# Two-layer transformer trunk: SwiGLU feed-forwards around three-kind hybrid attention

A Trainium2 kernel in Tile, and a series of changes to it. Each change is traced through the code, then its result is given.

Each of the two layers runs `ffn`, `mix` and `ffn` on 512 tokens held with features on partitions, and most fp32 matmul operands are split into a high and a low half, so that as a rule three TensorE passes give one product. `mix` projects the input, then runs the head families `c`, `a` and `b`; `period` interleaves the scores of one head, the transposes and value products of the previous head, and a queue of projection generators. VectorE, ScalarE and GpSimd do splits, softmax, rotary and scaling, while the sync queue moves weights and parks intermediates in DRAM. All on-chip tiles come from tagged slots; PSUM has three `m`, two `s`, two `t` and one `o` bank, and `psum` picks a tag from a running counter `turn`. Tracked data dependencies and slot releases order the engines, and most of the `mix` matmuls and transposes are kept in program order on TensorE.

## The inputs

The reference program's inputs, by name, type and shape:

~~~text
x: float32 [1, 512, 1024]
positions: int32 [1, 512]
ffn1_norm: float32 [2, 1024]
ffn1_wg: float32 [2, 1024, 2816]
ffn1_wu: float32 [2, 1024, 2816]
ffn1_wd: float32 [2, 2816, 1024]
mix_norm: float32 [2, 1024]
w_in: float32 [2, 1024, 2290]
mla_q_norm: float32 [2, 192]
mla_kv_norm: float32 [2, 128]
mla_w_uq: float32 [2, 192, 576]
mla_w_ukv: float32 [2, 128, 768]
nsa_pe_k: float32 [2, 32, 64]
nsa_pe_v: float32 [2, 32, 64]
nsa_phi_k1: float32 [2, 2048, 64]
nsa_phi_k2: float32 [2, 64, 64]
nsa_phi_v1: float32 [2, 2048, 64]
nsa_phi_v2: float32 [2, 64, 64]
diff_lq1: float32 [2, 32]
diff_lk1: float32 [2, 32]
diff_lq2: float32 [2, 32]
diff_lk2: float32 [2, 32]
diff_sub_norm: float32 [2, 64]
w_out: float32 [2, 1024, 1024]
ffn2_norm: float32 [2, 1024]
ffn2_wg: float32 [2, 1024, 2816]
ffn2_wu: float32 [2, 1024, 2816]
ffn2_wd: float32 [2, 2816, 1024]
final_norm: float32 [1024]
~~~

## The kernel

This version passes the check below.

~~~python
import math
from itertools import islice
from contextlib import ExitStack
import concourse.bass as bass
import concourse.tile as tile
from concourse import mybir
from concourse._compat import with_exitstack
F32 = mybir.dt.float32
F32R = mybir.dt.float32r
BF16 = mybir.dt.bfloat16
I32 = mybir.dt.int32
AF = mybir.ActivationFunctionType
ALU = mybir.AluOpType
AX = mybir.AxisListType
P = 128
T = 512
NT = T // P
D = 1024
KD = D // P
DFF = 2816
KF = DFF // P
L = 2
EPS = 1e-6
NB = 17
WPAD = 2 * (T + 32)
A_SCALE = 96.0 ** -0.5
B_SCALE = 64.0 ** -0.5
C_SCALE = 32.0 ** -0.5
INV_A = [float.fromhex(v) for v in (
    "0x1.0000000000000p+0", "0x1.c2ef780000000p-2", "0x1.8d27600000000p-3", "0x1.5dc95a0000000p-4",
    "0x1.3411900000000p-5", "0x1.0f53860000000p-6", "0x1.ddee9e0000000p-8", "0x1.a4ee400000000p-9",
    "0x1.72ba420000000p-10", "0x1.46831a0000000p-11", "0x1.1f91f00000000p-12", "0x1.fa8b860000000p-14",
    "0x1.be21880000000p-15", "0x1.88ec200000000p-16", "0x1.5a0f4e0000000p-17", "0x1.30c94e0000000p-18")]
INV_B = [float.fromhex(v) for v in (
    "0x1.0000000000000p+0", "0x1.8d27600000000p-3", "0x1.3411900000000p-5", "0x1.ddee9e0000000p-8",
    "0x1.72ba420000000p-10", "0x1.1f91f00000000p-12", "0x1.be21880000000p-15", "0x1.5a0f4e0000000p-17")]
INV_C = [float.fromhex(v) for v in (
    "0x1.0000000000000p+0", "0x1.3411900000000p-5", "0x1.72ba420000000p-10", "0x1.be21880000000p-15")]
T_POS = [(0, 0), (1, 0), (2, 0), (1, 384)]
C_ID, C_ONE, C_BLK, C_MSK, C_CM, C_C01, C_FRQ, C_SGN, C_END = 0, 128, 256, 384, 512, 640, 768, 771, 774
@with_exitstack
def tile_hybrid_trunk(ctx: ExitStack, tc: tile.TileContext, I, out, dbg=None):
    nc = tc.nc
    pe, ve, sc, gp, sy = nc.tensor, nc.vector, nc.scalar, nc.gpsimd, nc.sync
    cp = ctx.enter_context(tc.tile_pool(name="cp", bufs=1))
    wp = ctx.enter_context(tc.tile_pool(name="wp", bufs=1))
    bp = ctx.enter_context(tc.tile_pool(name="bp", bufs=1))
    tp = ctx.enter_context(tc.tile_pool(name="tp", bufs=1))
    sp = ctx.enter_context(tc.tile_pool(name="sp", bufs=1))
    pp = ctx.enter_context(tc.tile_pool(name="pp", bufs=1, space=bass.MemoryType.PSUM))
    dp = ctx.enter_context(tc.tile_pool(name="dp", bufs=1, space=bass.MemoryType.DRAM))
    uid = [0]
    def nm(s):
        uid[0] += 1
        return f"{s}_{uid[0]}"
    BANKS = {"m": 3, "s": 2, "t": 2, "o": 1}
    ALL = "mstmstmo"
    turn = [0]
    def psum(tags, shape=(P, T)):
        turn[0] += 1
        tag = tags[turn[0] % len(tags)]
        return pp.tile(list(shape), F32, tag=tag, name=nm("ps" + tag), bufs=BANKS[tag])
    def btile(dt=F32R, shape=(P, 2, T)):
        return bp.tile(list(shape), dt, tag="b", name=nm("b"), bufs=NB)
    PAIRS = {"qk": 8, "pt": 4}
    def pair(tag, dt=F32R):
        return bp.tile([P, 2, T], dt, tag=tag, name=nm(tag), bufs=PAIRS[tag])
    def tmp(dt=F32, shape=(P, T)):
        return tp.tile(list(shape), dt, tag="t", name=nm("t"), bufs=6)
    def wide():
        return tp.tile([P, 1280], F32, tag="pn", name=nm("pn"), bufs=4)
    def two():
        w = wide()
        return w[:, 0:T], w[:, T:2 * T]
    def loaded(src):
        t = tp.tile([P, T], F32, tag="xin", name=nm("xin"), bufs=2)
        sy.dma_start(t, src)
        return t
    def small(shape, tag, dt=F32, bufs=2):
        return sp.tile(list(shape), dt, tag=tag, name=nm(tag), bufs=bufs)
    def f32(ap):
        return ap.bitcast(F32) if ap.dtype == F32R else ap
    def split(src, hi, lo, scale=None, eng=ve):
        if scale is None:
            sc.copy(hi, src)
            return eng.tensor_tensor(lo, src, f32(hi), op=ALU.subtract)
        sc.mul(hi, src, scale)
        return eng.scalar_tensor_tensor(lo, src, scale, f32(hi), op0=ALU.mult, op1=ALU.subtract)
    def weights(src, rows=P, cols=8 * P, eng=gp):
        raw = wp.tile([P, 8 * P], F32, tag="raw", name=nm("raw"), bufs=2)
        sy.dma_start(raw[:rows, :cols], src)
        hl = wp.tile([P, 2, WPAD], F32R, tag="whl", name=nm("whl"), bufs=3)
        split(raw[:rows, :cols], hl[:rows, 0, :cols], hl[:rows, 1, :cols], eng=eng)
        return hl
    def move(dst, src):
        return sy.dma_start(f32(dst), f32(src))
    PASS = ((0, 0), (0, 1), (1, 0))
    def mm3(ps, pairs, first=True, last=True):
        n = len(pairs)
        for k, (w, x) in enumerate(pairs):
            for j, (a, b) in enumerate(PASS):
                pe.matmul(ps, w(a), x(b), start=first and k == 0 and j == 0, stop=last and k == n - 1 and j == 2)
    def rsqrt(ps, mul, r):
        ms, y = tmp(), tmp()
        sc.activation(y, ps, AF.Ln, bias=epst, scale=mul)
        ve.tensor_scalar(ms, ps, mul, EPS, op0=ALU.mult, op1=ALU.add)
        sc.activation(y, y, AF.Exp, scale=-0.5)
        ve.scalar_tensor_tensor(r, y, -0.5, y, op0=ALU.mult, op1=ALU.mult)
        ve.tensor_tensor(r, r, ms, op=ALU.mult)
        ve.scalar_tensor_tensor(r, r, 1.5, y, op0=ALU.add, op1=ALU.mult)
        return r
    cst = cp.tile([P, C_END], F32, name="cst")
    sy.dma_start(cst, I["consts"])
    ident = cst[:, C_ID:C_ID + P]
    ones = cst[:, C_ONE:C_ONE + P]
    blk = cst[:, C_BLK:C_BLK + P]
    cmask = cst[:, C_CM:C_CM + P].rearrange("p (i c) -> p i c", i=NT)
    c01 = cst[:, C_C01:C_C01 + P].rearrange("p (i c) -> p i c", i=NT)
    idb = cp.tile([P, P], BF16, name="idb")
    mskb = cp.tile([P, P], BF16, name="mskb")
    gp.tensor_copy(idb, ident)
    gp.tensor_copy(mskb, cst[:, C_MSK:C_MSK + P])
    epst = cp.tile([P, 1], F32, name="epst")
    gp.memset(epst, EPS)
    gains = cp.tile([P, 3 * L + 1, KD], F32, name="gains")
    sy.dma_start(gains, I["gains"])
    xs = [I["xT"]]
    class Normed:
        def __init__(self, gi, final=False):
            self.gi, self.final, self.hl, self.acc = gi, final, [], None
            if xs[-1] is not I["xT"] or gi:
                xs.append(dp.tile([P, KD, T], F32, name=nm("xs")))
            self.keep = xs[-1]
        def take(self, m, x):
            if self.keep is not I["xT"] and not self.final:
                sy.dma_start(self.keep[:, m], x)
            g = gains[:, self.gi, m:m + 1]
            if self.final:
                if m % 2 == 0:
                    self.pair = btile(F32)
                gp.tensor_scalar(self.pair[:, m % 2], x, g, None, op0=ALU.mult)
                self.hl.append(self.pair[:, m % 2])
            else:
                t = btile()
                split(x, t[:, 0], t[:, 1], g)
                self.hl.append(t)
            sq = tmp()
            sc.activation(sq, x, AF.Square)
            if self.acc is not None:
                gp.tensor_tensor(sq, sq, self.acc, op=ALU.add)
            self.acc = sq
        def total(self, product, tags="o"):
            self.sum = psum(tags)
            product(self.sum, ones, self.acc, start=True, stop=True)
    tabs = dp.tile([3, 2, P, T], F32, name="tabs")
    def rotary():
        pos_i = tmp(I32)
        sy.dma_start(pos_i, I["positions"].broadcast_to([P, T]))
        pos = tmp()
        ve.tensor_copy(pos, pos_i)
        c1 = 6.28125
        c2 = float.fromhex("0x1.fb4p-10")
        c3 = 2 * math.pi - c1 - c2
        for g in range(3):
            n, r = two()
            ve.tensor_scalar(r, pos, cst[:, C_FRQ + g:C_FRQ + g + 1], None, op0=ALU.mult)
            ve.tensor_scalar(n, r, 1.0 / (2 * math.pi), 12582912.0, op0=ALU.mult, op1=ALU.add)
            ve.tensor_scalar(n, n, -12582912.0, None, op0=ALU.add)
            for c in (c1, c2, c3):
                ve.scalar_tensor_tensor(r, n, -c, r, op0=ALU.mult, op1=ALU.add)
            ve.tensor_scalar(r, r, 3.1415925, -3.1415925, op0=ALU.min, op1=ALU.max)
            s, h = two()
            sc.activation(s, r, AF.Sin)
            sc.activation(h, r, AF.Sin, scale=0.5)
            ve.tensor_scalar(s, s, cst[:, C_SGN + g:C_SGN + g + 1], None, op0=ALU.mult)
            ve.tensor_tensor(h, h, h, op=ALU.mult)
            ve.tensor_scalar(h, h, -2.0, 1.0, op0=ALU.mult, op1=ALU.add)
            sy.dma_start(tabs[g, 0], h)
            sy.dma_start(tabs[g, 1], s)
    last_silu = [None]
    def ffn(l, xn, wgu, wd, nxt, hook=None):
        rs = None
        hs = []
        for f in range(KF):
            if f == 4 and hook:
                hook()
            pss = []
            for j in range(2):
                w = weights(wgu[l, f, j], eng=ve)
                pj = psum(ALL)
                mm3(pj, [((lambda a, k=k: w[:, a, k * P:(k + 1) * P]), (lambda b, k=k: xn.hl[k][:, b])) for k in range(KD)])
                pss.append(pj)
            if rs is None:
                xn.total(pe.matmul, ALL)
                rs = rsqrt(xn.sum, 1.0 / D, small([P, T], "rstd"))
            g, u = two()
            ve.tensor_tensor(g, pss[0], rs, op=ALU.mult)
            last_silu[0] = sc.activation(g, g, AF.Silu)
            ve.tensor_tensor(u, pss[1], rs, op=ALU.mult)
            gp.tensor_tensor(u, u, g, op=ALU.mult)
            ht = pair("qk") if f < 8 else pair("pt") if f < 12 else btile()
            split(u, ht[:, 0], ht[:, 1])
            hs.append(ht)
        for m in range(KD):
            py = psum(ALL)
            for c0 in range(0, KF, 8):
                n = min(8, KF - c0)
                w = weights(wd[l, m, :, c0 * P:(c0 + n) * P], cols=n * P, eng=ve)
                mm3(py, [((lambda a, k=k: w[:, a, k * P:(k + 1) * P]),
                          (lambda b, k=k: hs[c0 + k][:, b])) for k in range(n)],
                    first=c0 == 0, last=c0 + n == KF)
            x = loaded(xn.keep[:, m])
            xo = tmp()
            ve.scalar_tensor_tensor(xo, py, 0.5, x, op0=ALU.mult, op1=ALU.add)
            nxt.take(m, xo)
    SWAP16 = [(i + 16) % 32 for i in range(32)]
    SWAP8 = [i + 8 if i < 8 else i - 8 if i < 16 else i for i in range(32)]
    SWAP4 = [i + 4 if i < 4 else i - 4 if i < 8 else i for i in range(32)]
    def rope(src, cos, sin, swap, r0=0, r1=P, eng=gp):
        t, sw = tmp()[r0:r1], tmp()[r0:r1]
        ve.stream_shuffle(sw, src, swap)
        ve.tensor_tensor(t, src, cos[r0:r1], op=ALU.mult)
        eng.tensor_tensor(sw, sw, sin[r0:r1], op=ALU.mult)
        eng.tensor_tensor(t, t, sw, op=ALU.add)
        return t
    def tables(g, by):
        t = btile(F32)
        for j in range(2):
            gp.tensor_tensor(t[:, j], loaded(tabs[g, j]), by, op=ALU.mult)
        return t[:, 0], t[:, 1]
    def mm(*args, **kw):
        return tc.keep_in_program_order(pe.matmul(*args, **kw))
    def mm3y(ps, pairs):
        n = len(pairs)
        for k, (w, x) in enumerate(pairs):
            for j, (a, b) in enumerate(PASS):
                mm(ps, w(a), x(b), start=k == j == 0, stop=k == n - 1 and j == 2)
                yield
    def turn_tile(dst, src, idn):
        return tc.keep_in_program_order(pe.transpose(dst, src, idn))
    def scores(passes, out):
        w = wide()
        pn = [w[:, 0:128], w[:, 128:384], w[:, 384:768], w[:, 768:1280]]
        sm = small([P, NT], "sm", bufs=4)
        for i in range(NT):
            n = (i + 1) * P
            ps = psum("s")
            for j, (q, k) in enumerate(passes):
                mm(ps[:, :n], q[:, i * P:n], k[:, :n], start=j == 0, stop=False)
            mm(ps[:, n - P:n], idb, mskb, start=False, stop=True)
            nmx = small([P, 1], "nmx", bufs=8)
            ve.reduce_max(nmx, ps[:, :n], axis=AX.X, negate=True)
            sc.activation(pn[i], ps[:, :n], AF.Exp, bias=nmx, accum_out=sm[:, i:i + 1])
            if i == NT - 1:
                out += [pn, sm]
            yield
    def turned(pn, pt):
        for b in range(3):
            bank = psum("t")
            for j in range(NT):
                bb, c = T_POS[j]
                if bb != b:
                    continue
                for i in range(j, NT):
                    o = c + (i - j) * P
                    turn_tile(bank[:, o:o + P], pn[i][:, j * P:(j + 1) * P], ident)
            n = 2 * P if b == 2 else T
            t = pair("pt") if b < 2 else tp.tile([P, 2, 2 * P], F32R, tag="pt2", name=nm("pt2"), bufs=2)
            split(bank[:, :n], t[:, 0, :n], t[:, 1, :n])
            pt.append(t)
            yield
    def weigh(po, pt, v, first, last):
        for j in range(NT):
            b, c = T_POS[j]
            ph, pl = (pt[b][:, k, c:c + T - j * P] for k in range(2))
            mm(po[:, j * P:], v[:, j], ph, start=first and j == 0, stop=False, skip_group_check=True)
            mm(po[:64, j * P:], v[:, j, 0:64], pl, start=False, stop=last and j == NT - 1, skip_group_check=True)
            if j == 0:
                yield
        yield
    def fold(po, dst):
        sc.copy(dst, po[64:128])
        ve.tensor_tensor(dst, po[0:64], dst, op=ALU.add)
    def scale_rows(pn, f):
        for i in range(NT):
            if i < 2:
                sc.mul(pn[i], pn[i], f[:, i:i + 1])
            else:
                ve.tensor_scalar(pn[i], pn[i], f[:, i:i + 1], None, op0=ALU.mult)
    def period(front, back, items, order):
        n = sum(k for k, _ in items)
        queue = [g for _, g in items]
        done, dots = 0, 0
        def work(upto):
            nonlocal done
            while queue and done < upto:
                if next(queue[0], queue) is queue:
                    queue.pop(0)
                else:
                    done += 1
        total = order.count(".")
        for c in order:
            if c == ".":
                dots += 1
                work(n * dots / total)
            elif c == "f" and front:
                next(front, None)
            elif c == "b" and back:
                next(back, None)
        for g in (front, back):
            for _ in g or ():
                pass
        while queue:
            for _ in queue.pop(0):
                pass
    def mix(l, xn, nxt):
        xg = xn.hl
        with tc.issue_after(last_silu[0].ins):
            table_set = sc.preload_act_table_set("natural_log_exp_and_others")
        rs = []
        S = {}
        ot = [None] * 8
        def norm():
            xn.total(mm)
            with tc.issue_after(table_set.ins):
                rs.append(rsqrt(xn.sum, 1.0 / D, small([P, T], "rstd")))
        def norm_token():
            ps = psum("t")
            for i in range(NT):
                turn_tile(ps[:, i * 32:(i + 1) * 32], rs[0][:32, i * P:(i + 1) * P], ident[:32, :32])
            rn = small([P, NT], "rn")
            ve.tensor_copy(rn, ps[:, :P].rearrange("p (i c) -> p i c", i=NT)[:, :, 0])
            rs.append(rn)
        def project(c, done, eng=gp):
            w = weights(I["w_in"][l, c], eng=eng)
            pj = psum("m")
            yield from mm3y(pj, [((lambda a, k=k: w[:, a, k * P:(k + 1) * P]), (lambda b, k=k: xg[k][:, b])) for k in range(KD)])
            done(pj)
        def project2(c0, c1):
            cs = []
            for c in (c0, c1):
                w = weights(I["w_in"][l, c], eng=ve)
                cs.append((c, w, psum("m")))
            for part in (range(KD - 1), range(KD - 1, KD)):
                for c, w, pj in cs:
                    for k in part:
                        for j, (a, b) in enumerate(PASS):
                            f = pe.matmul if c == c0 and k == j == 0 else mm
                            f(pj, w[:, a, k * P:(k + 1) * P], xg[k][:, b], start=k == j == 0, stop=k == KD - 1 and j == 2)
                    if c == c0 and part[0] == 0:
                        norm()
            for c, w, pj in cs:
                c_done(c, ve)(pj)
        def scaled(pj, by):
            t = tmp()
            ve.tensor_tensor(t, pj, by, op=ALU.mult)
            return t
        def halves(t, scale=None):
            hl = btile()
            n = t.shape[0]
            split(t, hl[:n, 0], hl[:n, 1], scale)
            return hl
        def park(t):
            d = dp.tile([P] + list(t.shape[1:]), F32, name=nm("park"))
            sy.dma_start(d, f32(t))
            return d
        def values(w2, key, eng=gp):
            w = [weights(w2[l, p], eng=eng) for p in range(2)]
            v = S[key] = [btile(shape=(P, NT, 2, P)) for _ in range(2)]
            for i in range(NT):
                if i % 2 == 0:
                    pj = psum("m")
                o = 2 * P * (i % 2)
                yield from mm3y(pj[:, o:o + 2 * P], [((lambda a, k=k: xg[k][:, a, i * P:(i + 1) * P]),
                                                      (lambda b, k=k: w[k // 4][:, b, k % 4 * 2 * P:(k % 4 + 1) * 2 * P])) for k in range(KD)])
                if i % 2:
                    for j in (i - 1, i):
                        for c in range(2):
                            src = pj[:, (j % 2 * 2 + c) * P:(j % 2 * 2 + c + 1) * P].rearrange("p (h d) -> p h d", h=2)
                            split(src, v[c][:, j, :, 0:64], v[c][:, j, :, 64:128], rs[1][:, j:j + 1])
        def gathered(po, n, s):
            if s == 0:
                S["of"] = tmp()
            fold(po, S["of"][64 * s:64 * s + 64])
            if s == 1:
                ot[n] = halves(S["of"])
        def c_init():
            S["tab"] = tables(2, rs[0])
            dl = small([P, 4, 32], "dl", bufs=1)
            sy.dma_start(dl, I["diff_l"][l:l + 1].broadcast_to([P, 4, 32]))
            dn = S["dn"] = small([P, 1], "dn")
            sy.dma_start(dn, I["sub_norm"][l])
            lam0 = 0.8 - 0.6 * math.exp(-0.3 * l)
            ve.tensor_tensor(dl[:, 0:2], dl[:, 0:2], dl[:, 2:4], op=ALU.mult)
            le = small([P, 2], "le")
            ve.reduce_sum(le, dl[:, 0:2], axis=AX.X)
            sc.activation(le, le, AF.Exp)
            nlam = S["nlam"] = small([P, 1], "nlam")
            ve.tensor_tensor(nlam, le[:, 1:2], le[:, 0:1], op=ALU.subtract)
            ve.tensor_scalar(nlam, nlam, -lam0, None, op0=ALU.add)
            ve.tensor_scalar(dn, dn, 1.0 - lam0, None, op0=ALU.mult)
        def c_done(c, eng=gp):
            def done(pj):
                if "tab" not in S:
                    c_init()
                S[c] = park(halves(rope(pj, *S["tab"], SWAP4, eng=eng), C_SCALE if c < 14 else None))
            return done
        def c_load(h):
            a, s = h // 2, h % 2
            qk = S["cqk", h] = [pair("qk"), pair("qk")]
            for c in range(2):
                src = S[12 + 2 * c + a][64 * s:64 * s + 64].rearrange("(m r) j n -> j r m n", m=2)
                for j in range(3):
                    move(qk[c][32 * j:32 * j + 32], src[PASS[j][1 - c]])
        def c_front(h):
            qk = S["cqk", h]
            pns = []
            for m in range(2):
                o = []
                yield from scores([(qk[0][:96, m], qk[1][:96, m])], o)
                ve.reciprocal(o[1], o[1])
                pns.append(o)
            (p1, s1), (p2, s2) = pns
            ve.tensor_scalar(s2, s2, S["nlam"], None, op0=ALU.mult)
            for j in range(NT):
                sc.mul(p2[j], p2[j], s2[:, j:j + 1])
                ve.scalar_tensor_tensor(p1[j], p1[j], s1[:, j:j + 1], p2[j], op0=ALU.mult, op1=ALU.add)
            S["c", h] = p1
        def c_back(h):
            a, s = h // 2, h % 2
            pt = []
            yield from turned(S["c", h], pt)
            po = psum("o")
            yield from weigh(po, pt, S["cv"][a][:, :, s], True, True)
            if s == 0:
                S["of"] = tmp()
            fold(po, S["of"][64 * s:64 * s + 64])
            if s == 1:
                q = S["csq"] = tmp()
                S["cof"] = S["of"]
                sc.activation(q, S["of"], AF.Square)
        def c_norm(a):
            pj = psum("t")
            mm(pj, blk, S["csq"], start=True, stop=True)
            of = S["cof"]
            ve.tensor_tensor(of, of, rsqrt(pj, 1.0 / 64, tmp()), op=ALU.mult)
            ot[a] = park(halves(of, S["dn"]))
            yield
        def a_query0(pj):
            mg = S["mg"]
            t = scaled(pj, rs[0])
            q = S["aq0"] = tmp()
            sc.activation(q, t, AF.Square)
            S["ca0"] = halves(t, mg[:, 0:1])
        def a_query1(pj):
            mg = S["mg"]
            t = S["at1"] = scaled(pj, rs[0])
            q = S["aq1"] = tmp()
            sc.activation(q[:64], t[:64], AF.Square)
            ca1 = S["ca1"] = halves(t[:64], mg[:64, 1:2])
            kp = rope(t[64:96], loaded(tabs[0, 0]), loaded(tabs[0, 1]), SWAP16, 64, 96)
            split(kp, ca1[64:96, 0], ca1[64:96, 1])
        def a_norm():
            pq = psum("t")
            mm(pq, ones, S["aq0"], start=True, stop=False)
            mm(pq, ones[:64], S["aq1"][:64], start=False, stop=True)
            rq = rsqrt(pq, 1.0 / 192, tmp())
            ta = S["ta"] = btile(F32)
            ve.tensor_scalar(ta[0:64, 0], rq[0:64], A_SCALE, None, op0=ALU.mult)
            for j in range(2):
                ve.scalar_tensor_tensor(ta[64:96, j], loaded(tabs[0, j])[64:96], A_SCALE, rq[64:96], op0=ALU.mult, op1=ALU.mult)
            yield
            gps = psum("t")
            for i in range(NT):
                turn_tile(gps[:, i * 32:(i + 1) * 32], S["at1"][96:128, i * P:(i + 1) * P], ident[96:128, 96:128])
            gate = S["gate"] = small([P, NT, 32], "gate", bufs=1)
            gf = gate.rearrange("p i c -> p (i c)")
            sc.activation(gf, gps[:, :P], AF.Exp, scale=-1.0)
            ve.tensor_scalar(gf, gf, 1.0, None, op0=ALU.add)
            ve.reciprocal(gf, gf)
            yield
        def a_latent0(pj):
            mg = S["mg"] = small([P, 3], "mg")
            sy.dma_start(mg, I["mla_g"][l])
            t = S["at2"] = scaled(pj, rs[0])
            q = S["aq2"] = tmp()
            sc.activation(q, t, AF.Square)
        def a_latent1():
            t = S["at2"]
            pk = psum("t")
            mm(pk, ones, S["aq2"], start=True, stop=True)
            rk = rsqrt(pk, 1.0 / P, tmp())
            ve.scalar_tensor_tensor(t, t, S["mg"][:, 2:3], rk, op0=ALU.mult, op1=ALU.mult)
            S["ca2"] = halves(t)
            yield
        def a_values(a):
            ca2 = S["ca2"]
            w = S["wa", a] = weights(I["w_a"][l, a], cols=640)
            pj = psum("m")
            for i in range(NT):
                yield from mm3y(pj[:, i * P:(i + 1) * P], [((lambda b: ca2[:, b, i * P:(i + 1) * P]), (lambda c: w[:, c, 384:512]))])
            v = S["av", a] = bp.tile([P, NT, 2, P], F32R, tag="qk", name=nm("qk"), bufs=PAIRS["qk"])
            p4 = pj.rearrange("p (i h d) -> p i h d", i=NT, h=2)
            split(p4, v[:, :, :, 0:64], v[:, :, :, 64:128])
        def a_keys(a):
            ca1, ca2, w = S["ca1"], S["ca2"], S["wa", a]
            pk = psum("m")
            yield from mm3y(pk, [((lambda c: w[:, c, 512:640]), (lambda b: ca2[:, b]))])
            for j in range(2):
                k = S["ak", 2 * a + j] = pair("qk")
                split(pk[64 * j:64 * j + 64], k[0:64, 0], k[0:64, 1])
                move(k[64:96], ca1[64:96])
        def a_query(h):
            a, s = h // 2, h % 2
            w, ca0, ca1, ta = S["wa", a], S["ca0"], S["ca1"], S["ta"]
            q = S["aq", h] = pair("qk")
            pj = psum("m")
            yield from mm3y(pj[:96], [((lambda c: w[:, c, 96 * s:96 * s + 96]), (lambda b: ca0[:, b])),
                                      ((lambda c: w[:64, c, 192 + 96 * s:192 + 96 * s + 96]), (lambda b: ca1[:64, b]))])
            t, sw = tmp(), tmp()
            ve.tensor_tensor(t[:96], pj[:96], ta[:96, 0], op=ALU.mult)
            ve.stream_shuffle(sw[64:96], pj[64:96], SWAP16)
            gp.tensor_tensor(sw[64:96], sw[64:96], ta[64:96, 1], op=ALU.mult)
            gp.tensor_tensor(t[64:96], t[64:96], sw[64:96], op=ALU.add)
            split(t[:96], q[:96, 0], q[:96, 1])
        def a_front(h):
            q, k = S["aq", h], S["ak", h]
            o = []
            yield from scores([(q[:96, b], k[:96, c]) for c, b in PASS], o)
            pn, sm = S["a", h] = o
            ve.reciprocal(sm, sm)
            scale_rows(pn, sm)
        def a_back(h):
            a, s = h // 2, h % 2
            pt = []
            yield from turned(S["a", h][0], pt)
            po = psum("o")
            yield from weigh(po, pt, S["av", a][:, :, s], True, True)
            gathered(po, 2 + a, s)
            if s == 1 and a < 2:
                ot[2 + a] = park(ot[2 + a])
        def b_rope(c):
            def done(pj):
                if "tabb" not in S:
                    S["tabb"] = tables(1, rs[0])
                S["b", c] = park(halves(rope(pj, *S["tabb"], SWAP8), B_SCALE if c < 6 else None))
            return project(c, done)
        def b_token():
            def done(pj):
                S["b", 9] = park(halves(scaled(pj, rs[0])))
            return project(9, done)
        def compress(n):
            d, phi, pe_t = (S["b", 8], I["phi_k1"], I["pe_k"]) if n == "k" else (S["b", 9], I["phi_v1"], I["pe_v"])
            pt = small([64, 32], "pe", bufs=1)
            sy.dma_start(pt, pe_t[l])
            ph = small([64, 2, 32], "peh", F32R, bufs=1)
            split(pt, ph[:, 0], ph[:, 1])
            xt = wp.tile([P, 2, WPAD], F32R, tag="whl", name=nm("whl"), bufs=3)
            k = xt.rearrange("p j (g n) -> p j g n", g=2)
            src = d.rearrange("(g d) j n -> d j g n", g=2)
            pb = ph.unsqueeze(2).broadcast_to([64, 2, 2, 32])
            for j in range(2):
                move(k[0:64, j, :, 0:T], src[:, j])
                move(k[64:128, j, :, 0:T - 8], src[:, j, :, 8:])
                move(k[0:64, j, :, T:], pb[:, j])
                move(k[64:128, j, :, T:T + 24], pb[:, j, :, 8:])
            xk = xt.rearrange("p j (g n b) -> p j g n b", g=2, b=16)
            w = weights(phi[l])
            pj = psum("m")
            p3 = pj[:, :68].rearrange("p (g n) -> p g n", g=2)
            yield from mm3y(p3, [((lambda a, b=b: w[:, a, b * P:(b + 1) * P]), (lambda a, b=b: xk[:, a, :, :, b])) for b in range(8)])
            y1 = small([64, 2, 34], "y1", bufs=1)
            sc.copy(y1, p3[64:128])
            bias = small([64, 1], "cb")
            ve.tensor_tensor(bias, p3[0:64, 0, 32:33], y1[:, 0, 33:34], op=ALU.add)
            z = small([64, 2, 32], "cz", bufs=1)
            gp.memset(z, 0.0)
            ve.scalar_tensor_tensor(z[:, :, 0:31], p3[0:64, :, 0:31], bias, y1[:, :, 1:32], op0=ALU.add, op1=ALU.add)
            e = small([64, 2, 32], "ce", bufs=1)
            sc.activation(e, z, AF.Exp, scale=-1.0)
            ve.tensor_scalar(e, e, 1.0, None, op0=ALU.add)
            ve.reciprocal(e, e)
            ve.tensor_tensor(z, z, e, op=ALU.mult)
            zh = S["z", n] = small([64, 2, 64], "czh", F32R)
            split(z.rearrange("p g c -> p (g c)"), zh[:, 0], zh[:, 1])
        def b_queries(i):
            q = pair("qk")
            src = S["b", 3 + i].rearrange("(s d) j n -> j d s n", s=2)
            for j in range(2):
                move(q[64 * j:64 * j + 64], src[j])
            S["q", 2 * i], S["q", 2 * i + 1] = q[:, 0], q[:, 1]
        def compressed0():
            zk, zv = S["z", "k"], S["z", "v"]
            p2h = weights(I["phi2"][l], 64, 192)
            pj = psum("m")
            yield from mm3y(pj[:, :64], [((lambda a: p2h[:64, a, 0:128]), (lambda b: zk[:, b]))])
            kc = S["kc"] = small([P, 2, 2, 32], "kc", F32R, bufs=1)
            split(pj[:, :64].rearrange("p (g c) -> p g c", g=2), kc[:, :, 0], kc[:, :, 1])
            pj = psum("m")
            for g in range(2):
                yield from mm3y(pj[:32, 64 * g:64 * g + 64], [((lambda a: zv[:, a, 32 * g:32 * g + 32]), (lambda b: p2h[:64, b, 128:192]))])
            vc = small([32, 2, P], "vc", F32R, bufs=1)
            split(pj[:32, :P].rearrange("p (g d) -> p g d", g=2), vc[:, :, 0:64], vc[:, :, 64:128])
            vca = S["vca"] = small([P, 6, P], "vca", F32R, bufs=1)
            gp.memset(f32(vca), 0.0)
            for h in range(6):
                r = 32 * (h % 4)
                move(vca[r:r + 32, h], vc[:, h // 3])
        def compressed1():
            kc = S["kc"]
            S["ct"] = []
            for i0 in (0, 2):
                t = tmp()
                S["ct"].append(t)
                t4 = t[:, :384].rearrange("p (i h c) -> p i h c", i=2, h=6)
                for i in range(2):
                    p4 = psum("m")[:, :384].rearrange("p (h b c) -> p h b c", h=6, b=2)
                    for h in range(6):
                        mm(p4[:, h], S["q", h][:, (i0 + i) * P:(i0 + i + 1) * P], kc[:, h // 3], start=True, stop=True)
                        yield
                    ve.tensor_tensor(t4[:, i], p4[:, :, 0], cmask[:, i0 + i].unsqueeze(1).broadcast_to([P, 6, 32]), op=ALU.add)
                    ve.tensor_tensor(t4[:, i], p4[:, :, 1], t4[:, i], op=ALU.add)
                mx = small([P, 2, 6], "cmx")
                ve.reduce_max(mx, t4, axis=AX.X)
                ve.tensor_tensor(t4, t4, mx.unsqueeze(3).broadcast_to([P, 2, 6, 32]), op=ALU.subtract)
                sc.activation(t[:, :384], t[:, :384], AF.Exp)
                ve.reduce_sum(mx, t4, axis=AX.X)
                ve.reciprocal(mx, mx)
                gc = S["gate"][:, i0:i0 + 2, 0:18].rearrange("p i (h b) -> p i h b", b=3)[:, :, :, 0]
                ve.tensor_tensor(mx, mx, gc, op=ALU.mult)
                gp.tensor_tensor(t4, t4, c01[:, i0:i0 + 2].unsqueeze(2).broadcast_to([P, 2, 6, 32]), op=ALU.mult)
                gp.tensor_tensor(t4, t4, mx.unsqueeze(3).broadcast_to([P, 2, 6, 32]), op=ALU.mult)
        def compressed2():
            pca = S["pca"] = [btile(), btile()]
            cb = [psum("t"), psum("t")]
            for i in range(NT):
                t, o, r = S["ct"][i // 2], i * P, i % 2 * 192
                turn_tile(cb[0][:, o:o + P], t[:, r:r + P], ident)
                turn_tile(cb[1][:64, o:o + P], t[:, r + P:r + 192], ident)
            split(cb[0], pca[0][:, 0], pca[0][:, 1])
            split(cb[1][:64], pca[1][:64, 0], pca[1][:64, 1])
            yield
        def b_keys(c, g):
            k = S["k", c, g] = btile()
            for d in range(2):
                S["last"] = move(k[64 * d:64 * d + 64], S["b", 6 + c][64 * g:64 * g + 64])
        def b_front(h, c):
            k = S["k", c, h // 3]
            o = []
            yield from scores([(S["q", h], k[:, j]) for j in range(2)], o)
            pn, sm = S["b", h, c] = o
            ve.reciprocal(sm, sm)
            ve.tensor_tensor(sm, sm, S["gate"][:, :, 3 * h + 1 + c], op=ALU.mult)
            scale_rows(pn, sm)
        def b_back(h, c):
            g, s = h // 3, h % 2
            pt = []
            yield from turned(S["b", h, c][0], pt)
            if c == 0:
                S["po"] = psum("o")
            po = S["po"]
            yield from weigh(po, pt, S["bv"][c][:, :, g], c == 0, False)
            if c == 1:
                n = P if h < 4 else 64
                pa, va = S["pca"][h // 4], S["vca"]
                mm(po, va[:n, h], pa[:n, 0], start=False, stop=False, skip_group_check=True)
                mm(po[:64], va[:n, h, 0:64], pa[:n, 1], start=False, stop=True, skip_group_check=True)
                gathered(po, 5 + h // 2, s)
        def out_init():
            S["x"] = []
            with tc.issue_after(S["last"].ins):
                for i in range(4):
                    t = btile()
                    move(t, ot[i])
                    ot[i] = t
                for m in range(0, KD, 2):
                    t = btile(F32)
                    sy.dma_start(t, xn.keep[:, m:m + 2])
                    S["x"] += [t[:, 0], t[:, 1]]
        def out_part(m, c0, tags="m"):
            x = S["x"]
            w = weights(I["w_out"][l, m, :, c0 * P:(c0 + 4) * P], cols=4 * P, eng=ve if c0 else gp)
            py = psum(tags)
            yield from mm3y(py, [((lambda a, k=k: w[:, a, k * P:(k + 1) * P]), (lambda b, k=k: ot[c0 + k][:, b])) for k in range(4)])
            ve.tensor_tensor(x[m], py, x[m], op=ALU.add)
            if c0:
                nxt.take(m, x[m])
        def do(f, *args):
            f(*args)
            return
            yield
        CP, AP, BP = "f.f..f.f.bf.bf.bf.bf.b...", "ff.b.f.b.f.b.b.b..", "ff.b.f.b.f.b.b.b."
        P1 = lambda c, done: (24, project(c, done))
        BR = lambda c: (24, b_rope(c))
        CP, AP, BP = "f.f..f.f.bf.bf.bf.bf.b...", "ff.b.f.b.f.b.b.b..", "ff.b.f.b.f.b.b.b."
        P1 = lambda c, done: (24, project(c, done))
        BR = lambda c: (24, b_rope(c))
        AV, AK, AQ = (lambda a: (12, a_values(a))), (lambda a: (3, a_keys(a))), (lambda h: (6, a_query(h)))
        project2(12, 14)
        c_load(0), c_load(1)
        V = values(I["w_vc"], "cv", ve)
        for c in (13, 15):
            for _ in project(c, c_done(c, ve), ve):
                pass
        norm_token()
        for _ in V:
            pass
        period(c_front(0), None, [P1(2, a_latent0), P1(0, a_query0)], CP)
        c_load(2)
        period(c_front(1), c_back(0), [(1, a_latent1()), P1(1, a_query1), BR(8)], CP)
        c_load(3)
        period(c_front(2), c_back(1), [(2, a_norm()), (24, b_token()), AV(0), AK(0)], CP)
        period(c_front(3), c_back(2), [AQ(0), (1, c_norm(0)), BR(3), AQ(1)], CP)
        period(a_front(0), c_back(3), [BR(4), BR(5)], AP)
        period(a_front(1), a_back(0), [AV(1), AK(1), AQ(2), (1, c_norm(1)), (24, compress("k")), AQ(3)], AP)
        period(a_front(2), a_back(1), [BR(6), BR(7)], AP)
        V = values(I["w_vb"], "bv")
        period(a_front(3), a_back(2), [AV(2), AK(2), AQ(4), (24, compress("v")), AQ(5)], AP)
        for i in range(3):
            b_queries(i)
        b_keys(0, 0)
        period(a_front(4), a_back(3), [(48, islice(V, 48)), (9, compressed0())], AP)
        b_keys(1, 0)
        period(a_front(5), a_back(4), [(16, islice(V, 16)), (24, compressed1()), (32, V)], AP)
        out_init()
        n = [(h, c) for h in range(6) for c in range(2)]
        part = (st for m in range(KD) for st in out_part(m, 0))
        O = lambda k: (k, islice(part, k))
        period(b_front(0, 0), a_back(5), [O(8), (1, compressed2())], BP)
        for j in range(12):
            if j == 4:
                b_keys(0, 1), b_keys(1, 1)
            period(b_front(*n[j + 1]) if j < 11 else None, b_back(*n[j]), [O(8)], BP)
        for _ in part:
            pass
        for m in range(KD):
            for _ in out_part(m, 4, ALL):
                pass
    nx = Normed(0)
    for m in range(KD):
        nx.take(m, loaded(I["xT"][:, m]))
    for l in range(L):
        xn, nx = nx, Normed(3 * l + 1)
        ffn(l, xn, I["ffn1_gu"], I["ffn1_d"], nx, rotary if l == 0 else None)
        if dbg == "ffn1":
            break
        xn, nx = nx, Normed(3 * l + 2)
        mix(l, xn, nx)
        if dbg == "mix":
            break
        xn, nx = nx, Normed(3 * l + 3, l == L - 1)
        ffn(l, xn, I["ffn2_gu"], I["ffn2_d"], nx)
    if dbg:
        for m in range(KD):
            sy.dma_start(out[:, m], loaded(nx.keep[:, m]))
        return
    nx.total(pe.matmul)
    rs = rsqrt(nx.sum, 1.0 / D, small([P, T], "rstd"))
    for m in range(KD):
        o = tmp()
        (gp if m % 3 == 2 else ve).tensor_tensor(o, nx.hl[m], rs, op=ALU.mult)
        sy.dma_start(out[:, m], o)
def _consts():
    import numpy as np
    c = np.zeros((P, C_END), np.float32)
    i = np.arange(P)
    c[:, C_ID:C_ID + P] = np.eye(P)
    c[:, C_ONE:C_ONE + P] = 1.0
    c[:, C_BLK:C_BLK + P] = (i[:, None] // 64 == i[None, :] // 64)
    c[:, C_MSK:C_MSK + P] = np.where(i[None, :] > i[:, None], -1e30, 0.0)
    for t in range(NT):
        q = t * P + i[:, None]
        j = np.arange(32)[None, :]
        ok = (16 * j + 31 <= q) & (j < 31)
        c[:, C_CM + 32 * t:C_CM + 32 * t + 32] = np.where(ok, 0.0, -1e30)
        c[:, C_C01 + 32 * t:C_C01 + 32 * t + 32] = ok
    for g, (inv, per) in enumerate(((INV_A, 32), (INV_B, 64), (INV_C, 32))):
        n = len(inv)
        for p in range(P):
            r = p % per
            if r < 2 * n:
                c[p, C_FRQ + g] = inv[r % n]
                c[p, C_SGN + g] = -1.0 if r < n else 1.0
    return c
def _lay(inputs):
    import numpy as np
    v = {k: np.asarray(a) for k, a in inputs.items()}
    o = {"consts": _consts()}
    o["xT"] = v["x"][0].T.reshape(KD, P, T).transpose(1, 0, 2)
    o["positions"] = v["positions"]
    g = [v[n][l] for l in range(L) for n in ("ffn1_norm", "mix_norm", "ffn2_norm")] + [v["final_norm"]]
    o["gains"] = np.stack(g).reshape(3 * L + 1, KD, P).transpose(2, 0, 1)
    for f in ("ffn1", "ffn2"):
        w = np.stack([v[f + "_wg"], v[f + "_wu"]], 1)
        o[f + "_gu"] = w.reshape(L, 2, KD, P, KF, P).transpose(0, 4, 1, 3, 2, 5).reshape(L, KF, 2, P, KD * P)
        o[f + "_d"] = v[f + "_wd"].reshape(L, KF, P, KD, P).transpose(0, 3, 2, 1, 4).reshape(L, KD, P, KF * P)
    B, C = 352, 352 + 1170
    cols = list(range(0, 128)) + list(range(128, 192)) + list(range(320, 352))
    gates = list(range(B + 1152, B + 1170))
    wi = v["w_in"]
    pad = np.zeros((L, D, 14), np.float32)
    bq = list(range(B, B + 384))
    kv = B + 384
    part = {n: list(range(kv + 128 * j, kv + 128 * j + 128)) for j, n in enumerate(("kc", "vc", "ks", "vs", "kw", "vw"))}
    rest = list(range(192, 320)) + bq + part["ks"] + part["kw"] + part["kc"] + part["vc"] + part["vs"] + part["vw"] + list(range(C, C + 768))
    w = np.concatenate([wi[:, :, cols], wi[:, :, gates], pad, wi[:, :, rest]], 2)
    wk = w.reshape(L, 2, KD // 2, P, 18, P)
    o["w_in"] = w.reshape(L, KD, P, 18, P).transpose(0, 3, 2, 1, 4).reshape(L, 18, P, KD * P)[:, :16]
    for n, c in (("w_vb", 10), ("w_vc", 16)):
        o[n] = wk[:, :, :, :, c:c + 2].transpose(0, 1, 3, 2, 4, 5).reshape(L, 2, P, KD * P)
    zero = np.zeros((L, 64), np.float32)
    o["mla_g"] = np.stack([v["mla_q_norm"][:, :P], np.concatenate([v["mla_q_norm"][:, P:], zero], 1), v["mla_kv_norm"]], 2)
    uq = np.concatenate([v["mla_w_uq"], np.zeros((L, 64, 576), np.float32)], 1).reshape(L, 2, P, 3, 192)
    kvw = v["mla_w_ukv"].reshape(L, P, 3, 2, 2, 64)
    o["w_a"] = np.concatenate([uq[:, 0], uq[:, 1], kvw[:, :, :, :, 1].reshape(L, P, 3, P), kvw[:, :, :, :, 0].reshape(L, P, 3, P)],
                              3).transpose(0, 2, 1, 3)
    for n in "kv":
        ph = v[f"nsa_phi_{n}1"].reshape(L, 2, 2, 8, 64, 64)
        o[f"phi_{n}1"] = ph.transpose(0, 2, 4, 3, 1, 5).reshape(L, P, 8 * P)
        o[f"pe_{n}"] = v[f"nsa_pe_{n}"].transpose(0, 2, 1)
    o["phi2"] = np.concatenate([v["nsa_phi_k2"], v["nsa_phi_k2"], v["nsa_phi_v2"]], 2)
    o["diff_l"] = np.stack([v["diff_lq1"], v["diff_lq2"], v["diff_lk1"], v["diff_lk2"]], 1)
    o["sub_norm"] = np.concatenate([v["diff_sub_norm"], v["diff_sub_norm"]], 1)[:, :, None]
    rows = list(range(768, 1024)) + list(range(768))
    wo = v["w_out"][:, rows]
    o["w_out"] = wo.reshape(L, KD, P, KD, P).transpose(0, 3, 2, 1, 4).reshape(L, KD, P, KD * P)
    return {k: np.ascontiguousarray(a) for k, a in o.items()}
def kernel(**inputs):
    import numpy as _np
    import concourse.bacc as _bacc
    import concourse.tile as _tile
    from concourse import mybir as _mybir
    from concourse.bass_utils import run_bass_kernel_spmd as _run
    nc = _bacc.Bacc("TRN2", target_bir_lowering=False, num_devices=1)
    arrays, args = {}, {}
    for name, a in _lay(inputs).items():
        arrays[f"in_{name}_dram"] = a
        args[name] = nc.dram_tensor(f"in_{name}_dram", a.shape, _mybir.dt.from_np(a.dtype), kind="ExternalInput").ap()
    out = nc.dram_tensor("out_0_dram", (P, KD, T), F32, kind="ExternalOutput").ap()
    with _tile.TileContext(nc, schedule_with_timeline_sim=True) as tc:
        tile_hybrid_trunk(tc, args, out)
    r = _run(nc, [arrays], core_ids=[0])
    got = r.results[0]["out_0_dram"]
    return _np.ascontiguousarray(got.transpose(1, 0, 2).reshape(D, T).T[None])
~~~

## The check

Each version is built for the chip and then run in the instruction-level simulator with its race detector on. The run must end, and the outputs must be finite and agree with the reference within bounds. A version can fail by a data race (a PSUM bank conflict among them), a semaphore race, a deadlock, NaN or inf, wrong values, a read of memory that it has not written, or a refusal by the build. The simulator fills memory that was never written with NaN and refuses most reads of bytes that still belong to an earlier tile. Tile gives a tile its slot at its first write; tiles of one tag take their slots in the order in which the code first writes them, while other ready work may be reordered; a deadlock over slots is found when the kernel is built.

## Change 1, to the kernel above

~~~diff
--- before.py
+++ after.py
@@ -706,16 +706,16 @@
         for _ in V:
             pass
         period(c_front(0), None, [P1(2, a_latent0), P1(0, a_query0)], CP)
-        c_load(2)
+        c_load(1), c_load(2)
         period(c_front(1), c_back(0), [(1, a_latent1()), P1(1, a_query1), BR(8)], CP)
         c_load(3)
         period(c_front(2), c_back(1), [(2, a_norm()), (24, b_token()), AV(0), AK(0)], CP)
         period(c_front(3), c_back(2), [AQ(0), (1, c_norm(0)), BR(3), AQ(1)], CP)
         period(a_front(0), c_back(3), [BR(4), BR(5)], AP)
-        period(a_front(1), a_back(0), [AV(1), AK(1), AQ(2), (1, c_norm(1)), (24, compress("k")), AQ(3)], AP)
+        period(a_front(1), a_back(0), [AV(1), AK(1), AQ(2), (1, c_norm(1)), AQ(3), (24, compress("k"))], AP)
         period(a_front(2), a_back(1), [BR(6), BR(7)], AP)
         V = values(I["w_vb"], "bv")
-        period(a_front(3), a_back(2), [AV(2), AK(2), AQ(4), (24, compress("v")), AQ(5)], AP)
+        period(a_front(3), a_back(2), [AV(2), AK(2), AQ(4), AQ(5), (24, compress("v"))], AP)
         for i in range(3):
             b_queries(i)
         b_keys(0, 0)
~~~

The change calls `c_load(1)` a second time beside `c_load(2)`, and moves `compress("k")` and `compress("v")` behind `AQ(3)` and `AQ(5)` in their periods. Two things are to be checked: whether the eight `qk` slots can hold the repeated pair along with the pairs still to be read, and whether the three `whl` slots serve `S["wa", a]`, `xt` and the `phi` weights in the new order.

The first `c_load(1)` fills two `qk` tiles and the second stores two new ones under `S["cqk", 1]` before `c_front(1)` looks the key up. The first two have no reader, so their slots return when their DMAs end. `c_front(0)` is drained by then, so `c_load(2)` brings the live count to four.

The peak during `a_front(1)` is `S["av", 0]`, one key and one query, then `S["av", 1]`, two keys and two queries: eight. During `a_front(3)` it is again two value tiles, three keys and three queries. The tile of `b_queries(2)` is a ninth. It waits for `a_front(4)` to release a slot, and its first reader is `compressed1`, one period later, so nothing circular forms.

`AQ(3)` is the last reader of `S["wa", 1]`, and `AQ(5)` of `S["wa", 2]`. Each `compress` now starts behind that reader and takes `xt` and the `phi` weights, two of three `whl` slots. The period after `compress("v")` takes two for `V` and one for `phi2`. `S["b", 8]` and `S["b", 9]` are parked periods earlier.

Verdict: it passes the check.

Result: the version passed the check.

## Change 2, to the kernel above

~~~diff
--- before.py
+++ after.py
@@ -149,8 +149,8 @@
             if self.acc is not None:
                 gp.tensor_tensor(sq, sq, self.acc, op=ALU.add)
             self.acc = sq
-        def total(self, product, tags="o"):
-            self.sum = psum(tags)
+        def total(self, product):
+            self.sum = psum("o")
             product(self.sum, ones, self.acc, start=True, stop=True)
     tabs = dp.tile([3, 2, P, T], F32, name="tabs")
     def rotary():
@@ -191,7 +191,7 @@
                 mm3(pj, [((lambda a, k=k: w[:, a, k * P:(k + 1) * P]), (lambda b, k=k: xn.hl[k][:, b])) for k in range(KD)])
                 pss.append(pj)
             if rs is None:
-                xn.total(pe.matmul, ALL)
+                xn.total(pe.matmul)
                 rs = rsqrt(xn.sum, 1.0 / D, small([P, T], "rstd"))
             g, u = two()
             ve.tensor_tensor(g, pss[0], rs, op=ALU.mult)
@@ -216,12 +216,12 @@
     SWAP16 = [(i + 16) % 32 for i in range(32)]
     SWAP8 = [i + 8 if i < 8 else i - 8 if i < 16 else i for i in range(32)]
     SWAP4 = [i + 4 if i < 4 else i - 4 if i < 8 else i for i in range(32)]
-    def rope(src, cos, sin, swap, r0=0, r1=P, eng=gp):
+    def rope(src, cos, sin, swap, r0=0, r1=P):
         t, sw = tmp()[r0:r1], tmp()[r0:r1]
         ve.stream_shuffle(sw, src, swap)
         ve.tensor_tensor(t, src, cos[r0:r1], op=ALU.mult)
-        eng.tensor_tensor(sw, sw, sin[r0:r1], op=ALU.mult)
-        eng.tensor_tensor(t, t, sw, op=ALU.add)
+        gp.tensor_tensor(sw, sw, sin[r0:r1], op=ALU.mult)
+        gp.tensor_tensor(t, t, sw, op=ALU.add)
         return t
     def tables(g, by):
         t = btile(F32)
@@ -331,15 +331,15 @@
             rn = small([P, NT], "rn")
             ve.tensor_copy(rn, ps[:, :P].rearrange("p (i c) -> p i c", i=NT)[:, :, 0])
             rs.append(rn)
-        def project(c, done, eng=gp):
-            w = weights(I["w_in"][l, c], eng=eng)
+        def project(c, done):
+            w = weights(I["w_in"][l, c])
             pj = psum("m")
             yield from mm3y(pj, [((lambda a, k=k: w[:, a, k * P:(k + 1) * P]), (lambda b, k=k: xg[k][:, b])) for k in range(KD)])
             done(pj)
         def project2(c0, c1):
             cs = []
             for c in (c0, c1):
-                w = weights(I["w_in"][l, c], eng=ve)
+                w = weights(I["w_in"][l, c])
                 cs.append((c, w, psum("m")))
             for part in (range(KD - 1), range(KD - 1, KD)):
                 for c, w, pj in cs:
@@ -350,7 +350,7 @@
                     if c == c0 and part[0] == 0:
                         norm()
             for c, w, pj in cs:
-                c_done(c, ve)(pj)
+                c_done(c)(pj)
         def scaled(pj, by):
             t = tmp()
             ve.tensor_tensor(t, pj, by, op=ALU.mult)
@@ -364,8 +364,8 @@
             d = dp.tile([P] + list(t.shape[1:]), F32, name=nm("park"))
             sy.dma_start(d, f32(t))
             return d
-        def values(w2, key, eng=gp):
-            w = [weights(w2[l, p], eng=eng) for p in range(2)]
+        def values(w2, key):
+            w = [weights(w2[l, p]) for p in range(2)]
             v = S[key] = [btile(shape=(P, NT, 2, P)) for _ in range(2)]
             for i in range(NT):
                 if i % 2 == 0:
@@ -399,11 +399,11 @@
             ve.tensor_tensor(nlam, le[:, 1:2], le[:, 0:1], op=ALU.subtract)
             ve.tensor_scalar(nlam, nlam, -lam0, None, op0=ALU.add)
             ve.tensor_scalar(dn, dn, 1.0 - lam0, None, op0=ALU.mult)
-        def c_done(c, eng=gp):
+        def c_done(c):
             def done(pj):
                 if "tab" not in S:
                     c_init()
-                S[c] = park(halves(rope(pj, *S["tab"], SWAP4, eng=eng), C_SCALE if c < 14 else None))
+                S[c] = park(halves(rope(pj, *S["tab"], SWAP4), C_SCALE if c < 14 else None))
             return done
         def c_load(h):
             a, s = h // 2, h % 2
@@ -447,7 +447,8 @@
             ot[a] = park(halves(of, S["dn"]))
             yield
         def a_query0(pj):
-            mg = S["mg"]
+            mg = S["mg"] = small([P, 3], "mg")
+            sy.dma_start(mg, I["mla_g"][l])
             t = scaled(pj, rs[0])
             q = S["aq0"] = tmp()
             sc.activation(q, t, AF.Square)
@@ -480,8 +481,6 @@
             ve.reciprocal(gf, gf)
             yield
         def a_latent0(pj):
-            mg = S["mg"] = small([P, 3], "mg")
-            sy.dma_start(mg, I["mla_g"][l])
             t = S["at2"] = scaled(pj, rs[0])
             q = S["aq2"] = tmp()
             sc.activation(q, t, AF.Square)
@@ -698,30 +697,29 @@
         AV, AK, AQ = (lambda a: (12, a_values(a))), (lambda a: (3, a_keys(a))), (lambda h: (6, a_query(h)))
         project2(12, 14)
         c_load(0), c_load(1)
-        V = values(I["w_vc"], "cv", ve)
-        for c in (13, 15):
-            for _ in project(c, c_done(c, ve), ve):
-                pass
+        for _ in project(13, c_done(13)):
+            pass
         norm_token()
-        for _ in V:
+        V = values(I["w_vc"], "cv")
+        for _ in islice(V, 48):
             pass
-        period(c_front(0), None, [P1(2, a_latent0), P1(0, a_query0)], CP)
+        period(c_front(0), None, [(48, V), P1(15, c_done(15))], CP)
         c_load(2)
-        period(c_front(1), c_back(0), [(1, a_latent1()), P1(1, a_query1), BR(8)], CP)
+        period(c_front(1), c_back(0), [P1(0, a_query0), P1(1, a_query1)], CP)
         c_load(3)
-        period(c_front(2), c_back(1), [(2, a_norm()), (24, b_token()), AV(0), AK(0)], CP)
-        period(c_front(3), c_back(2), [AQ(0), (1, c_norm(0)), BR(3), AQ(1)], CP)
-        period(a_front(0), c_back(3), [BR(4), BR(5)], AP)
+        period(c_front(2), c_back(1), [P1(2, a_latent0), (2, a_norm()), BR(8), (1, a_latent1())], CP)
+        period(c_front(3), c_back(2), [(24, b_token()), AV(0), (1, c_norm(0)), AK(0), AQ(0), BR(3)], CP)
+        period(a_front(0), c_back(3), [AQ(1), BR(4)], AP)
         period(a_front(1), a_back(0), [AV(1), AK(1), AQ(2), (1, c_norm(1)), (24, compress("k")), AQ(3)], AP)
-        period(a_front(2), a_back(1), [BR(6), BR(7)], AP)
+        period(a_front(2), a_back(1), [BR(5), BR(6)], AP)
         V = values(I["w_vb"], "bv")
         period(a_front(3), a_back(2), [AV(2), AK(2), AQ(4), (24, compress("v")), AQ(5)], AP)
         for i in range(3):
             b_queries(i)
         b_keys(0, 0)
-        period(a_front(4), a_back(3), [(48, islice(V, 48)), (9, compressed0())], AP)
+        period(a_front(4), a_back(3), [BR(7), (24, islice(V, 24)), (9, compressed0())], AP)
         b_keys(1, 0)
-        period(a_front(5), a_back(4), [(16, islice(V, 16)), (24, compressed1()), (32, V)], AP)
+        period(a_front(5), a_back(4), [(16, islice(V, 16)), (24, compressed1()), (56, V)], AP)
         out_init()
         n = [(h, c) for h in range(6) for c in range(2)]
         part = (st for m in range(KD) for st in out_part(m, 0))
~~~

The change puts every `total` in PSUM tag `o`, drops most engine arguments in `rope` and `mix`, moves the `mg` load, and reschedules projections and values across periods. Two things are to be checked: whether each `ffn` leaves the `o` bank free of unread `pss` tiles when `xn.total` writes it, and whether the six `t` slots can serve `a_norm` beside `S["at1"]`, `S["at2"]`, `S["aq2"]` and `S["of"]`.

`psum` raises `turn` at each call, and under `ALL = "mstmstmo"` it picks the letter at `turn % 8`. The first `ffn` makes 44 + 1 + 8 = 53 calls. `mix` makes 249 in the new order too: 104 in `scores`, 66 in `turned`, 16 for `po`, 16 in `out_part`, 14 projections and 33 others. So the second `ffn` of layer 0 starts at 302, and its first two `pss` tiles, turns 303 and 304, get `o` and `m`.

`pss[0]` is written first and takes the one `o` bank. Its reader is `ve.tensor_tensor(g, pss[0], rs, op=ALU.mult)`. `rs` needs `rsqrt` of `xn.sum`, and the first write of `xn.sum`, in `total`, needs the bank that `pss[0]` holds. The three wait on each other for ever.

In `a_norm` the `pq` matmuls finish `aq0` and `aq1`, which leaves four `t` tiles: `at1`, `at2`, `aq2` and `of`. `y` and `ms` make six. `r` waits until the transposes into `gps` release `S["at1"]`; they need neither `r` nor an SBUF slot, so no circle forms there. The build stops on the `o` bank.

Verdict: it deadlocks.

Result: the version deadlocked.

~~~text
DeadlockException: Deadlock detected!
Tile peh_1970_12085 (needed by I-12086, InstTensorCopy from kernel.py::85) is waiting for a slot of tag 'peh' of pool 'sp' (bufs=1); all of that tag's slots are held by peh_1893_11729.
Tile cz_1982_12154 (needed by I-12155, InstMemset from kernel.py::576) is waiting for a slot of tag 'cz' of pool 'sp' (bufs=1); all of that tag's slots are held by cz_1905_11798.
Tile xin_1268_7687 (needed by I-7688, InstDMACopy from kernel.py::77) is waiting for a slot of tag 'xin' of pool 'tp' (bufs=2); all of that tag's slots are held by xin_1246_7502, xin_1257_7594.
Tile pso_1065_5973 (needed by I-5974, InstMatmult from kernel.py::154) is waiting for a slot of tag 'o' of pool 'pp' (bufs=1); all of that tag's slots are held by pso_1061_5918.
[cut]
~~~

## Change 3, to the kernel above

~~~diff
--- before.py
+++ after.py
@@ -149,8 +149,8 @@
             if self.acc is not None:
                 gp.tensor_tensor(sq, sq, self.acc, op=ALU.add)
             self.acc = sq
-        def total(self, product, tags="o"):
-            self.sum = psum(tags)
+        def total(self, product):
+            self.sum = psum("o")
             product(self.sum, ones, self.acc, start=True, stop=True)
     tabs = dp.tile([3, 2, P, T], F32, name="tabs")
     def rotary():
@@ -191,7 +191,7 @@
                 mm3(pj, [((lambda a, k=k: w[:, a, k * P:(k + 1) * P]), (lambda b, k=k: xn.hl[k][:, b])) for k in range(KD)])
                 pss.append(pj)
             if rs is None:
-                xn.total(pe.matmul, ALL)
+                xn.total(pe.matmul)
                 rs = rsqrt(xn.sum, 1.0 / D, small([P, T], "rstd"))
             g, u = two()
             ve.tensor_tensor(g, pss[0], rs, op=ALU.mult)
@@ -705,28 +705,28 @@
         norm_token()
         for _ in V:
             pass
+        VB = values(I["w_vb"], "bv")
         period(c_front(0), None, [P1(2, a_latent0), P1(0, a_query0)], CP)
         c_load(2)
-        period(c_front(1), c_back(0), [(1, a_latent1()), P1(1, a_query1), BR(8)], CP)
+        period(c_front(1), c_back(0), [(1, a_latent1()), P1(1, a_query1), (48, islice(VB, 48))], CP)
         c_load(3)
-        period(c_front(2), c_back(1), [(2, a_norm()), (24, b_token()), AV(0), AK(0)], CP)
-        period(c_front(3), c_back(2), [AQ(0), (1, c_norm(0)), BR(3), AQ(1)], CP)
-        period(a_front(0), c_back(3), [BR(4), BR(5)], AP)
-        period(a_front(1), a_back(0), [AV(1), AK(1), AQ(2), (1, c_norm(1)), (24, compress("k")), AQ(3)], AP)
-        period(a_front(2), a_back(1), [BR(6), BR(7)], AP)
-        V = values(I["w_vb"], "bv")
-        period(a_front(3), a_back(2), [AV(2), AK(2), AQ(4), (24, compress("v")), AQ(5)], AP)
+        period(c_front(2), c_back(1), [(2, a_norm()), (48, VB), AV(0), AK(0)], CP)
+        period(c_front(3), c_back(2), [AQ(0), (1, c_norm(0)), BR(8), AQ(1)], CP)
+        period(a_front(0), c_back(3), [(24, b_token()), BR(3)], AP)
+        period(a_front(1), a_back(0), [AV(1), AK(1), AQ(2), (1, c_norm(1)), BR(4), AQ(3)], AP)
+        period(a_front(2), a_back(1), [BR(5), (24, compress("k"))], AP)
+        period(a_front(3), a_back(2), [AV(2), AK(2), AQ(4), BR(6), AQ(5)], AP)
         for i in range(3):
             b_queries(i)
         b_keys(0, 0)
-        period(a_front(4), a_back(3), [(48, islice(V, 48)), (9, compressed0())], AP)
+        period(a_front(4), a_back(3), [(24, compress("v")), BR(7)], AP)
         b_keys(1, 0)
-        period(a_front(5), a_back(4), [(16, islice(V, 16)), (24, compressed1()), (32, V)], AP)
         out_init()
+        part = (st for m in range(KD) for st in out_part(m, 0))
+        period(a_front(5), a_back(4), [(9, compressed0()), (12, islice(part, 12)), (24, compressed1())], AP)
         n = [(h, c) for h in range(6) for c in range(2)]
-        part = (st for m in range(KD) for st in out_part(m, 0))
         O = lambda k: (k, islice(part, k))
-        period(b_front(0, 0), a_back(5), [O(8), (1, compressed2())], BP)
+        period(b_front(0, 0), a_back(5), [O(12), (1, compressed2())], BP)
         for j in range(12):
             if j == 4:
                 b_keys(0, 1), b_keys(1, 1)
~~~

The change computes the `bv` values early, shifts the B projections, compression and `out_init` between periods, and makes every `total` use PSUM tag `o`. Two things are to be checked: whether the 17 `b` slots cover `bv` alongside `xg`, `cv`, `S["ta"]`, `S["tabb"]` and the latent tiles, and whether in each `ffn` no `pss` tile awaiting `rs` holds the bank that `xn.total` needs.

`xg` holds eight `b` slots. When `BR(8)` reaches its `done`, `S["cv"][1]`, `S["ca0"]`, `S["ca1"]`, `S["ca2"]`, `S["ta"]` and two `bv` tiles make 15, because `c_back(1)` was the last reader of `S["cv"][0]`. `S["tabb"]` and the parked `halves` tile make 17. The period before peaks at 16, and `b_token` in the period after reaches 17 again. At `j == 4` two `bv`, one old key, four `x`, six `ot`, two `pca` and two new keys are 17. The slots suffice.

Given `ALL`, `psum` picks `ALL[turn % 8]`. The first `ffn` makes 44 + 1 + 8 = 53 calls, and the rearranged `mix` still makes 249, since each generator runs once to its end. The second `ffn` of layer 0 starts at 302, so `pss[0]` has turn 303, index 7, tag `o`.

That tag has one bank, and `pss[0]` takes it by its earlier write. Its reader, the multiply into `g`, needs `rs`. `rs` needs `xn.sum`. The matmul in `total` that first writes `xn.sum` needs the `o` bank. The circle is closed and the build cannot place the tile.

Verdict: it deadlocks.

Result: the version deadlocked.

~~~text
DeadlockException: Deadlock detected!
Tile peh_1998_12288 (needed by I-12289, InstTensorCopy from kernel.py::85) is waiting for a slot of tag 'peh' of pool 'sp' (bufs=1); all of that tag's slots are held by peh_1932_11993.
Tile cz_2013_12366 (needed by I-12367, InstMemset from kernel.py::577) is waiting for a slot of tag 'cz' of pool 'sp' (bufs=1); all of that tag's slots are held by cz_1944_12066.
Tile xin_1268_7687 (needed by I-7688, InstDMACopy from kernel.py::77) is waiting for a slot of tag 'xin' of pool 'tp' (bufs=2); all of that tag's slots are held by xin_1246_7502, xin_1257_7594.
Tile pso_1065_5973 (needed by I-5974, InstMatmult from kernel.py::154) is waiting for a slot of tag 'o' of pool 'pp' (bufs=1); all of that tag's slots are held by pso_1061_5918.
[cut]
~~~

## Change 4, to the kernel above

~~~diff
--- before.py
+++ after.py
@@ -149,8 +149,8 @@
             if self.acc is not None:
                 gp.tensor_tensor(sq, sq, self.acc, op=ALU.add)
             self.acc = sq
-        def total(self, product, tags="o"):
-            self.sum = psum(tags)
+        def total(self, product):
+            self.sum = psum("o")
             product(self.sum, ones, self.acc, start=True, stop=True)
     tabs = dp.tile([3, 2, P, T], F32, name="tabs")
     def rotary():
@@ -191,7 +191,7 @@
                 mm3(pj, [((lambda a, k=k: w[:, a, k * P:(k + 1) * P]), (lambda b, k=k: xn.hl[k][:, b])) for k in range(KD)])
                 pss.append(pj)
             if rs is None:
-                xn.total(pe.matmul, ALL)
+                xn.total(pe.matmul)
                 rs = rsqrt(xn.sum, 1.0 / D, small([P, T], "rstd"))
             g, u = two()
             ve.tensor_tensor(g, pss[0], rs, op=ALU.mult)
~~~

The change removes the `tags` parameter of `total`, so the sum of squares in `ffn` goes to PSUM tag `o` instead of the next tag of `ALL`. Two things are to be checked: whether at every `ffn` call the single `o` bank is held by neither `pss` tile when `xn.total` writes `self.sum`, and whether `rsqrt` finishes reading `xn.sum` before a later `ALL` tile takes that bank.

The Trainium skill's page "PSUM — Partial Sum Buffer" gives eight banks per partition, and `BANKS` spends them as 3, 2, 2 and 1, the one being `o`. Each `psum` call advances `turn`. An `ffn` makes 44 + 1 + 8 = 53 calls and a `mix` 249, so the four `ffn` calls start at 0, 302, 355 and 657. With `ALL[turn % 8]` their first `pss` tags are `s` and `t`, `o` and `m`, `s` and `t`, `t` and `m`.

In the second call, `pss[0]` at turn 303 is written by `mm3` before `xn.total` and takes the `o` bank. The bank returns after `ve.tensor_tensor(g, pss[0], rs, op=ALU.mult)`. `rs` comes from `rsqrt(xn.sum, ...)`, and `self.sum` waits at its first write for the `o` bank. One slot, one holder, and the holder's reader needs the waiter: a deadlock at `total`.

In the other three calls a later `o` tile of `ALL` waits until the `Ln` activation and the `ms` multiply have both read `xn.sum`. Neither needs that later tile, so the second place holds. The second call never reaches it.

Verdict: it deadlocks.

Result: the version deadlocked.

~~~text
DeadlockException: Deadlock detected!
Tile peh_1977_12126 (needed by I-12127, InstTensorCopy from kernel.py::85) is waiting for a slot of tag 'peh' of pool 'sp' (bufs=1); all of that tag's slots are held by peh_1900_11770.
Tile cz_1989_12195 (needed by I-12196, InstMemset from kernel.py::577) is waiting for a slot of tag 'cz' of pool 'sp' (bufs=1); all of that tag's slots are held by cz_1912_11839.
Tile xin_1268_7687 (needed by I-7688, InstDMACopy from kernel.py::77) is waiting for a slot of tag 'xin' of pool 'tp' (bufs=2); all of that tag's slots are held by xin_1246_7502, xin_1257_7594.
Tile pso_1065_5973 (needed by I-5974, InstMatmult from kernel.py::154) is waiting for a slot of tag 'o' of pool 'pp' (bufs=1); all of that tag's slots are held by pso_1061_5918.
[cut]
~~~
